# A change to a kernel

A Trainium2 kernel in Tile. Each change is traced through the code before it is run; then its result is given, and at the end why.

## The inputs

From the reference program:

~~~python
D_MODEL = 2048
BATCH = 1
SEQ = 256
DEPTH = 1
PLE_DIM = 256
D_FF = 5632
RET_HEADS = 8
RET_DK = 128
RET_DV = 256
RET_CHUNK = 128
RET_THETA = 10000.0
ATT_HEADS = 16
ATT_KV_HEADS = 4
ATT_DH = 64
WINDOW = 128
ATT_BLOCK = 128
ROPE_THETA = 500000.0
ROPE_DIMS = ATT_DH // 4
LN_EPS = 1e-5
GN_EPS = 1e-5
RET_QK = RET_HEADS * RET_DK
RET_V = RET_HEADS * RET_DV
ATT_Q = ATT_HEADS * ATT_DH
ATT_KV = ATT_KV_HEADS * ATT_DH
IN_SIZES = (RET_QK, RET_QK, RET_V, RET_V, ATT_Q, ATT_KV, ATT_KV, D_MODEL, D_MODEL)
D_IN = sum(IN_SIZES)
SPLIT_POINTS = tuple(int(v) for v in np.cumsum(IN_SIZES)[:-1])
kernel_name = "hybrid_retention_swa_sink_macaron_deepnorm"
_drawn_inputs = setup_inputs
def setup_inputs(seed: int = 0) -> dict:
    key = jax.random.key(seed)
    ks = jax.random.split(key, 20)
    f32 = jnp.float32
    beta = (8.0 * DEPTH) ** -0.25
    def nrm(k, shape, scale):
        return jax.random.normal(k, shape, f32) * scale
    x = jax.random.normal(ks[0], (BATCH, SEQ, D_MODEL), f32)
    p = jax.random.normal(ks[1], (DEPTH, BATCH, SEQ, PLE_DIM), f32)
    offset = jax.random.randint(ks[2], (BATCH, 1), 0, 4096, dtype=jnp.int32)
    positions = offset + jnp.arange(SEQ, dtype=jnp.int32)[None, :]
    ln_g = 1.0 + nrm(ks[3], (DEPTH, 4, D_MODEL), 0.02)
    ln_b = nrm(ks[4], (DEPTH, 4, D_MODEL), 0.02)
    w_ffn1_gu = nrm(ks[5], (DEPTH, D_MODEL, 2 * D_FF), D_MODEL ** -0.5)
    w_ffn1_down = nrm(ks[6], (DEPTH, D_FF, D_MODEL), beta * D_FF ** -0.5)
    w_in = nrm(ks[7], (DEPTH, D_MODEL, D_IN), D_MODEL ** -0.5)
    ret_gn_g = 1.0 + nrm(ks[8], (DEPTH, RET_V), 0.02)
    att_sinks = nrm(ks[9], (DEPTH, ATT_HEADS), 1.0)
    w_ret_out = nrm(ks[10], (DEPTH, RET_V, D_MODEL), RET_V ** -0.5)
    w_att_out = nrm(ks[11], (DEPTH, ATT_Q, D_MODEL), ATT_Q ** -0.5)
    w_mix_out = nrm(ks[12], (DEPTH, D_MODEL, D_MODEL), beta * D_MODEL ** -0.5)
    w_ffn2_gu = nrm(ks[13], (DEPTH, D_MODEL, 2 * D_FF), D_MODEL ** -0.5)
    w_ffn2_down = nrm(ks[14], (DEPTH, D_FF, D_MODEL), beta * D_FF ** -0.5)
    w_ple_gate = nrm(ks[15], (DEPTH, D_MODEL, D_MODEL), D_MODEL ** -0.5)
    w_ple_proj = nrm(ks[16], (DEPTH, PLE_DIM, D_MODEL), beta * PLE_DIM ** -0.5)
    return {"x": x, "p": p, "positions": positions, "ln_g": ln_g, "ln_b": ln_b,
            "w_ffn1_gu": w_ffn1_gu, "w_ffn1_down": w_ffn1_down, "w_in": w_in,
            "ret_gn_g": ret_gn_g, "att_sinks": att_sinks, "w_ret_out": w_ret_out,
            "w_att_out": w_att_out, "w_mix_out": w_mix_out, "w_ffn2_gu": w_ffn2_gu,
            "w_ffn2_down": w_ffn2_down, "w_ple_gate": w_ple_gate, "w_ple_proj": w_ple_proj}
def setup_inputs(seed=0):
    import zlib
    import numpy as np
    out = dict(_drawn_inputs(seed))
    spreads = {}
    factors = {}
    for name, (base, spread) in spreads.items():
        noise = np.random.default_rng([zlib.crc32(name.encode()), seed]).standard_normal(out[name].shape)
        drawn = base * np.exp(spread * noise) if base else spread * noise
        out[name] = __import__('jax').numpy.asarray(drawn.astype(out[name].dtype))
    for name, factor in factors.items():
        out[name] = (out[name] * factor).astype(out[name].dtype)
    return out
~~~

## The kernel

This version passes the check below. Parts that the changes do not touch are left out, as marked.

~~~python
from contextlib import ExitStack
import concourse.bass as bass
import concourse.tile as tile
from concourse import mybir
from concourse._compat import with_exitstack
from concourse.masks import make_identity
F32 = mybir.dt.float32
F32R = mybir.dt.float32r
I32 = mybir.dt.int32
U16 = mybir.dt.uint16
AF = mybir.ActivationFunctionType
ALU = mybir.AluOpType
PSUM = bass.MemoryType.PSUM
P = 128
S = 256
# ... lines 16 to 21 left out
LN_EPS = 1e-5
GN_EPS = 1e-5
KD = D // P
# ... lines 25 to 29 left out
FRONT_PAIRS = 3
# ... lines 31 to 35 left out
LATE = {"f1": 9, "f2": 6}
SEVEN_DOWN = (6, 7, 8, 9)
DOWN = {
    "f1": ("TTPTTPPSTSTSPSTSPSPSPP", "PTSTSTSPSPSPSPSPSPPPPP"),
    "f2": ("TTPTTPSTSTSPSTSPSPSPSP", "PTSTSTSPSPSPSPSPSPPPPP"),
# ... lines 41 to 48 left out
def layer(ctx: ExitStack, tc: tile.TileContext, io):
# ... lines 50 to 52 left out
    big = ctx.enter_context(tc.tile_pool(name="big", bufs=1))
    slots = ctx.enter_context(tc.tile_pool(name="slots", bufs=SLOTS))
    small = ctx.enter_context(tc.tile_pool(name="small", bufs=3))
    dram = ctx.enter_context(tc.tile_pool(name="dram", bufs=1, space=bass.MemoryType.DRAM))
# ... lines 57 to 59 left out
    def banks(name):
        return [bank(name + str(j)) for j in range(2)]
    def slot(shape, dt, name):
        return slots.tile(shape, dt, tag="slot", name=name)
    def half(name):
        return slot([P, 2, 256], F32, name)
    plan = []
    def chunk_of(key):
        name, at = key[0], key[1:]
# ... lines 69 to 80 left out
    class Chunk:
        def __init__(self, key, pieces=1, queue=None):
            src = chunk_of(key)
            self.key, self.paired = key, key[0].endswith("_gu") or key[0][-1] == "2"
            self.name = "_".join(map(str, key))
# ... lines 86 to 90 left out
        def make_hi(self):
            self.hi, self.lo = (slot(list(self.raw.shape), F32R, w + self.name) for w in "hl")
        def make_part(self, at):
            split(self.hi[:, :, at], self.lo[:, :, at], self.raw[:, :, at])
        def begin(self):
            self.hi = slot(list(self.raw.shape), F32R, "h" + self.name)
            act.copy(self.hi, self.raw)
        def end(self):
            self.lo = slot(list(self.raw.shape), F32R, "l" + self.name)
            dve.tensor_tensor(self.lo, self.raw, self.hi, ALU.subtract)
        def transfer(self):
            self.lo = slot(list(self.raw.shape), F32R, "l" + self.name)
            act.mul(self.lo, self.raw, -1.0)
            pool.dma_start(self.lo, self.raw.bitcast(F32R), accum_op=ALU.add)
# ... lines 105 to 110 left out
        def columns(self, kk):
            return self.of(self.hi, kk), self.of(self.lo, kk)
    class Unit:
        begun, begins, lead = False, 1, 1
    class Single(Unit):
# ... lines 116 to 118 left out
        def load(self, **how):
            self.chunk = Chunk(self.key, **how)
        def begin(self):
            self.chunk.begin()
        def make(self):
            self.chunk.end()
    class Transferred(Single):
        lead = 3
        def begin(self):
            self.chunk.transfer()
        def make(self):
            self.chunk.begin()
# ... lines 131 to 166 left out
    class Prepared(Seven):
        loads, makes, keeps, time = 6, 3, 7, 21
        def load(self):
# ... lines 170 to 173 left out
            for w, v in zip(("hu", "lu", "hv", "lv"), put_by_sums.pop(self.key)):
# ... lines 175 to 187 left out
    def sums_ahead(items, wait, every):
# ... lines 189 to 194 left out
        for j, (key, _) in enumerate(items):
            a, b = pairs.pop()
# ... lines 197 to 223 left out
    def fill(must=False):
        while True:
# ... lines 226 to 231 left out
            first = loaded[0] if loaded else plan[0] if plan else None
            queued += sum(u.time for u in loaded)
            if plan and queued < room["far"] and plan[0].loads + first.makes <= left:
                u = plan.pop(0)
# ... lines 236 to 245 left out
    def make_next():
        u = loaded.pop(0)
# ... lines 248 to 251 left out
        for j, v in enumerate(loaded[:3]):
# ... lines 253 to 256 left out
    def take(key):
        if not ready:
            fill(True)
        u = ready.pop(0)
        assert u.key == key, (u.key, key)
        return u
    def done(u):
        room["used"] -= u.keeps
        fill()
    def slots_for_weights(n, ahead=45, far=90):
        room.update(slots=n, ahead=ahead, far=far)
# ... lines 268 to 272 left out
    def run_side(n=1):
        for _ in range(n):
            if side:
                side.pop(0)()
        if lazy and next(lazy[0], "end") == "end":
            lazy.pop(0)
    def features_chunk(key, n_k, rhs, ps):
        c, chunks = key[-1], n_k // 4
        u = take(key)
        hi, lo = u.chunk.hi, u.chunk.lo
        def high(kk):
            k = 4 * c + kk
            for f in range(2):
                pe.matmul(
                    ps[f], hi[:, kk, f * P : (f + 1) * P], rhs(k),
                    start=k == 0, stop=k == n_k - 1,
                )
        def low(kk):
            k = 4 * c + kk
            for f in range(2):
                pe.matmul(
                    ps[f][:, :S], lo[:, kk, f * P : (f + 1) * P], rhs(k)[:, :S],
# ... lines 295 to 306 left out
        done(u)
        run_side()
    def features_out(groups, n_k, rhs, before=None):
        for c in range(n_k // 4):
            if before is not None:
                before(c)
            for key, ps in groups:
                features_chunk(key + (c,), n_k, rhs, ps)
    class Sum:
        def __init__(self, ap, n):
            self.ap, self.n, self.left = ap, n, n
        def add(self, left, right):
            (ah, al), (bh, bl) = left, right
            o = self.ap
            if len(bh.shape) == 3:
                o = o.rearrange("p (g n) -> p g n", g=2)
            first = self.left == self.n
            self.left -= 1
            pe.matmul(o, al, bh, start=first, stop=False)
            pe.matmul(o, ah, bh, start=False, stop=False)
            pe.matmul(o, ah, bl, start=False, stop=self.left == 0)
    def half_of(a, t):
        return tuple(x[:, t * P : (t + 1) * P] for x in a)
    def tokens_chunk(chunk, k0, lhs, sums, ts, kks=(0, 1)):
        for kk in kks:
            for t in ts:
                sums[t].add(half_of(lhs(k0 + kk), t), chunk.columns(kk))
    def tokens_out(key, n_k, lhs, ps, n=512, before=None):
        nk = 1024 // n
        sums = [Sum(ps[t][:, :n], n_k) for t in range(2)]
        for c in range(n_k // nk):
            if before is not None:
                before(c)
            u = take(key + (c,))
            tokens_chunk(u.chunk, c * nk, lhs, sums, (0, 1), range(nk))
            done(u)
            run_side()
    def block_units(units, keys):
        for kind, p in units:
            if kind in "PT":
                plan.extend((Transferred if kind == "T" and n else Single)(keys(n, p)) for n in range(2))
            else:
                plan.append((Seven if kind == "S" else Prepared)(keys(0, p), keys(1, p)))
    def block(name, units, keys, lhs, forms, sums, fold, before=None, extra=None):
        sevens = [p for kind, p in units if kind not in "PT"]
        if sevens:
            p1, p6, p7, q5 = (Sum(b, len(sevens)) for b in extra or seven_banks(name))
        for j, (kind, p) in enumerate(units):
            if before is not None:
                before(j)
            if kind in "PT":
                for n in range(2):
                    u = take(keys(n, p))
                    tokens_chunk(u.chunk, 2 * p, lhs, [sums[t][n] for t in range(2)], (0, 1))
                    done(u)
                    run_side()
                continue
            u = take(keys(0, p))
            a11, a12 = (half_of(lhs(2 * p + e), 0) for e in range(2))
            a22 = half_of(lhs(2 * p + 1), 1)
            f5, f6, f7, f3 = forms(p)
            q2, q3, q4 = sums[0][0], sums[0][1], sums[1][0]
            steps = [
                (p1, a11, u.b11), (q2, a12, u.b21), (q3, f3, u.b22), (q5, f5, u.t1),
                (p7, f7, u.t3), (p6, f6, u.t2), (q4, a22, u.t4),
            ]
            if p == sevens[-1]:
                steps = [steps[j] for j in (0, 3, 5, 4, 1, 2, 6)]
            for to, left, right in steps:
                to.add(left, right)
            done(u)
            run_side()
            if p == sevens[-1]:
                fold(p1.ap, p6.ap, p7.ap, q5.ap)
    def seven_banks(name):
        return [bank(f"{name}s{j}") for j in range(4)]
    def seven_forms(full, hi, lo):
        a11, a21 = (full[:, 0::2, t * P : (t + 1) * P] for t in range(2))
        a12, a22 = (full[:, 1::2, t * P : (t + 1) * P] for t in range(2))
        raw = slot([P, 8, P], F32, "sums")
        f5, f6, f7, f3 = (raw[:, 2 * j : 2 * j + 2, :] for j in range(4))
        dve.tensor_tensor(f5, a21, a22, ALU.subtract)
        dve.tensor_tensor(f7, a11, a21, ALU.subtract)
        dve.tensor_tensor(f6, f5, a11, ALU.subtract)
        dve.tensor_tensor(f3, a12, f6, ALU.add)
        act.copy(hi, raw)
        along(0, lambda: dve.tensor_tensor(lo, raw, hi, ALU.subtract))
        return lambda e: [(hi[:, 2 * j + e, :], lo[:, 2 * j + e, :]) for j in range(4)]
    def whole(parts, name):
        full = slot([P, 4, S], F32, name)
        n = 4 // len(parts)
        for j, v in enumerate(parts):
            dve.tensor_tensor(full[:, n * j : n * j + n], v[:, :, :S], v[:, :, S:], ALU.add)
        return full
    def forms_of(parts, name):
        hi, lo = (slot([P, 8, P], F32R, name + w) for w in "hl")
        return seven_forms(whole(parts, name + "w"), hi, lo)
    def units_of(order, sevens, ahead=()):
        sevens, ahead = list(sevens), list(ahead)
        plain = [p for p in range(KD // 2) if p not in sevens + ahead]
        of = {"S": sevens, "D": ahead, "P": plain, "T": plain}
        return [(kind, of[kind].pop(0)) for kind in order]
    def block_sums(ps, units, n_k):
        s = sum(kind == "S" for kind, p in units)
        return [[Sum(ps[t][n], n_k - (2 * s if t and n else s)) for n in range(2)] for t in range(2)]
    def seven_common(p1, p6, p7, q5):
        e, w = slot([P, 2, 512], F32, "eve"), slot([P, 2, 512], F32, "evw")
        act.copy(e[:, 0], p1)
        dve.tensor_tensor(w[:, 0], e[:, 0], p6, ALU.add)
        dve.tensor_tensor(e[:, 1], w[:, 0], p7, ALU.add)
        dve.tensor_tensor(w[:, 0], q5, w[:, 0], ALU.subtract)
        dve.tensor_tensor(w[:, 1], q5, e[:, 1], ALU.subtract)
        return e, w
    def plan_features(keys, n_k):
        for c in range(n_k // 4):
            for key in keys:
                plan.append(Single(key + (c,)))
    def plan_tokens(key, n_k, nk=2):
        for c in range(n_k // nk):
            plan.append(Single(key + (c,)))
    def paired_out(key, n_k, lhs, ps, before=None):
        sums = [Sum(ps[t], n_k) for t in range(2)]
        for c in range(n_k // 2):
            if before is not None and c % 2 == 0:
                before(c // 2)
            u = take(key + (c,))
            tokens_chunk(u.chunk, 2 * c, lhs, sums, (0, 1))
            done(u)
            run_side()
    def held_out(steps, lhs, sums, of_columns, first_done, between, calm=2):
        kept = []
        for j, (key, k0, n) in enumerate(steps):
            u = take(key)
            kept.append(u)
            tokens_chunk(u.chunk, k0, lhs, [sums[t][n] for t in range(2)], (0,))
# ... lines 442 to 446 left out
            run_side()
            of_columns(0, j)
        first_done()
        for j, (key, k0, n) in enumerate(steps):
            for kk in range(2):
                tokens_chunk(kept[j].chunk, k0, lhs, [sums[t][n] for t in range(2)], (1,), (kk,))
                between(2 * j + kk + 1)
            done(kept[j])
# ... lines 455 to 516 left out
        at = slice(k0 % 8 * P, (k0 % 8 + nk) * P)
# ... lines 518 to 520 left out
        at = slice(k0 % 8 * P, (k0 % 8 + nk) * P)
# ... lines 522 to 525 left out
    def ln_turn(y, t, i, new, k0, nk, keep=None):
# ... lines 527 to 530 left out
        if keep is not None:
            full = keep[:, k0 % 4 : k0 % 4 + nk, t * P : (t + 1) * P]
            act.copy(full, ps)
            ps = full
        dst = new[:, k0 : k0 + nk, :]
        split(dst[:, :, t * P : (t + 1) * P], dst[:, :, S + t * P : S + (t + 1) * P], ps)
    class Norm:
        def __init__(self, cols, sums, combine, y, stats, i, eps, keepers, away, put_off):
            self.cols, self.sums, self.combine, self.y, self.stats = cols, sums, combine, y, stats
            self.i, self.eps, self.away, self.put_off = i, eps, away, put_off
            self.keep = {g: slot([P, 4, S], F32, f"keep{i}{g}") for g in keepers}
# ... lines 542 to 547 left out
        def sums_behind(self):
            while self.behind:
                self.columns(1, self.behind.pop(0))
# ... lines 551 to 563 left out
        def turn(self, t, c):
            args = self.y, t, self.i, self.new
# ... lines 566 to 568 left out
            if c == 0:
                for k0 in (0, 2):
                    ln_turn(*args, k0, 2, self.keep.get(c))
            else:
                ln_turn(*args, 4 * c, 4, self.keep.get(c))
        def follow(self, n, events):
            while events and events[0][0] == n:
                what = events.pop(0)[1]
# ... lines 577 to 586 left out
                else:
                    self.turned.append(what)
                    self.turn(*what)
        def run(self, steps, lhs, events, blks=(), calm=2):
            self.vectors = vectors.pop()
            table_of(AF.Sqrt)
            self.new = big.tile([P, KD, 512], F32R, tag="ht", name=f"ht{self.i}")
            per = len(steps) // len(self.cols)
            self.turned, events = [], list(events)
            def of_columns(t, j):
                if (j + 1) % per == 0 and (t or j + 1 < len(steps)):
                    if t:
                        self.behind.append(j // per)
                    else:
                        self.columns(t, j // per)
            held_out(steps, lhs, self.sums, of_columns, lambda: self.normal(0), lambda n: self.follow(n, events), calm)
            if blks:
                put_by(blks, lambda n: self.follow(2 * len(steps) + n, events))
            assert not events
        def part(self):
            parts = words_of(self.y[3].rearrange("p t n -> p (t n)"), f"ln{self.i}")
# ... lines 608 to 616 stand in the diff
        def put_away(self):
            if self.away is not None:
                for c in range(4):
                    sync.dma_start(self.away[c], self.y[c])
        def first(self, steps, lhs, sums, events):
            kept, events = [], list(events)
            for j, (key, k0, n) in enumerate(steps):
                u = take(key)
                kept.append(u)
                tokens_chunk(u.chunk, k0, lhs, [sums[t][n] for t in range(2)], (0,))
                fill()
                self.follow(j + 1, events)
            for j, (key, k0, n) in enumerate(steps):
                tokens_chunk(kept[j].chunk, k0, lhs, [sums[t][n] for t in range(2)], (1,))
                done(kept[j])
                self.follow(len(steps) + j + 1, events)
            assert not events and len(set(self.turned)) == 6
            self.put_away()
            table_of(AF.Silu if self.i < 2 else AF.Sigmoid)
    def block_stats(stats, y, col):
        for t in range(2):
# ... lines 638 to 649 left out
    def make_for_norm():
        if p_raws:
            raw, pt = p_raws.pop(), slot([P, 2, 512], F32R, "pt")
            split(pt[:, :, :S], pt[:, :, S:], raw)
            p_parts.append(pt)
    def put_by(blks, between):
        pt = p_parts.pop()
        lhs = lambda k: (pt[:, k, :S], pt[:, k, S:])
        done_blks = []
        for j, blk in enumerate(blks):
            u = take(("w_pp", blk, 0))
            ps = banks(f"pp{blk}")
            sums = [Sum(b, 2) for b in ps]
            for t in range(2):
                tokens_chunk(u.chunk, 0, lhs, sums, (t,))
                if t:
                    done(u)
                between(2 * j + t + 1)
            done_blks.append((blk, ps))
        for blk, ps in done_blks:
# ... lines 670 to 694 left out
    rows = {i: [dram.tile([P, 2, 512], F32, name=f"y{i}{c}") for c in range(4)] for i in range(2)}
# ... lines 696 to 730 left out
    def gu_units(name, j):
        if j == 0:
            return [("P", p) for p in range(KD // 2)]
        if name == "f2" and j in AHEAD:
            if j > 4:
                return units_of("PSDSSDSP", SEVEN, AHEAD[j])
            return units_of(*(("PPSDSDSP", SEVEN[:3]) if j % 2 else ("PPSSDSSP", SEVEN)), AHEAD[j])
        return units_of("PTSSTSST" if j >= LATE[name] else "PTSSPSST", SEVEN)
    def gu_keys(name, j):
        return lambda n, p: (name + "_gu", j, n, p)
    def down_units(name):
        n_held = HELD_PAIRS[name == "f2"]
        sevens = [2 * g + e for g in SEVEN_DOWN for e in range(2)]
        def ordered(kinds):
# ... lines 745 to 747 left out
            return [(kind, of[kind].pop(0)) for kind in kinds]
# ... lines 749 to 752 left out
    def plan_ffn(name):
        for j in range(KF // 4):
            block_units(gu_units(name, j), gu_keys(name, j))
        first, second, held = down_units(name)
        block_units(first, down_keys(name, 0))
        block_units(second, down_keys(name, 1))
        plan.extend(Single(down_keys(name, 1)(n, p)) for n in range(2) for p in held)
    def along(n, job):
        while len(side) <= n:
            side.append(idle)
        at = side[n]
        side[n] = job if at is idle else lambda: (at(), job())
# ... lines 765 to 771 left out
    def turn_words(parts, name):
        n = 2 * parts.shape[2] // P
        turns = slot([P, n, P], U16, name + "t")
        sync.dma_start_transpose(turns, parts.rearrange("p w n -> p (w n)"))
        return turns
    def join_words(raw, turns):
        words = raw.bitcast(U16).rearrange("p k (t n w) -> p w k t n", t=2, w=2)
        turns = turns.rearrange("p (w t k) n -> p w k t n", w=2, t=2)
        for w in range(2):
            act.copy(words[:, w], turns[:, w])
    def ffn(name, i, ht, norm, keep, residual, keepers, away):
        if i == 0:
            slots_for_weights(9)
        rhs = lambda k: (ht[:, k, :S], ht[:, k, S:])
        raws = []
        made = {}
        def forms(p):
            return made[p // 2](p % 2)
# ... lines 790 to 792 left out
        def turn(j, parts):
            turns = turn_words(parts, f"{name}{j}")
            later(4, lambda: join(j, turns))
        def join(j, turns):
            raw = slot([P, 4, S], F32, f"{name}a{j}")
            raws.append(raw)
            join_words(raw, turns)
        acts = {}
        def convert(g):
            hi, lo = (slot([P, 4, S], F32R, f"{name}a{w}{g}") for w in "hl")
            act.copy(hi, raws[g])
            along(0, lambda: dve.tensor_tensor(lo, raws[g], hi, ALU.subtract))
            acts[g] = hi, lo
        for j in range(KF // 4):
            extra = seven_banks(f"{name}{j}") if j and j % 2 == 0 else None
            pg, pu = banks(f"{name}g{j}"), banks(f"{name}u{j}")
# ... lines 809 to 815 left out
            sums = [[Sum((pg, pu)[n][t], n_of[t, n]) for n in range(2)] for t in range(2)]
            got = []
            if norm is not None and j == 0:
                front, units = units[:FRONT_PAIRS], units[FRONT_PAIRS:]
                steps = [(gu_keys(name, 0)(n, p), 2 * p, n) for _, p in front for n in range(2)]
                norm.first(steps, rhs, sums, (
                    (3, (1, 0)), (5, "more"), (5, (1, 1)), (7, (0, 2)), (8, (1, 2)), (9, "part"), (10, "go"),
                ))
                slots_for_weights(24)
            def before(u, j=j, offset=KD // 2 - len(units)):
                u += offset
                if j == 0 and norm is None and u % 2 == 0:
                    first_chunk(u // 2)
                    if u == 6:
                        slots_for_weights(24)
                    if u == 2:
                        load_constants()
                if j == 0 and u == 7:
                    for g in sorted({p // 2 for p in SEVEN}):
                        hi, lo = (slot([P, 8, P], F32R, f"{name}f{w}{g}") for w in "hl")
                        made[g] = seven_forms(keep[g], hi, lo)
                    if name == "f2":
                        g = AHEAD[1][0] // 2
                        made[g] = forms_of([ht[:, 4 * g : 4 * g + 4, :]], f"{name}f{g}")
                if name == "f2" and j in AHEAD and u == 0:
                    slots_for_weights(AHEAD_SLOTS - j)
                if j == KF // 4 - 1 and u in (4, 6):
                    convert(u // 2 - 2)
            block(f"{name}{j}", units, gu_keys(name, j), rhs, forms, sums, lambda *a: got.extend(seven_common(*a)), before, extra)
            if got:
                g, v = got
                for x, ps in ((g, pg), (v, pu)):
# ... lines 848 to 851 left out
            else:
                v = slot([P, 2, 512], F32, f"{name}v{j}")
                for t in range(2):
                    act.activation(v[:, t], pg[t], AF.Silu)
# ... lines 856 to 859 left out
        def others(n, ahead=45):
            slots_for_weights(SLOTS - 4 - n - (2 if lazy else 0), ahead, max(90, ahead + 12))
        lhs = lambda k: tuple(a[:, k % 4, :] for a in acts[k // 4])
        y = {}
        space = big.tile([P, 2 * len(SEVEN_DOWN), 8, P], F32R, tag="ht", name=name + "forms")
        made = {}
        first, second, held = down_units(name)
        n_of = {}
        for b, units in enumerate((first, second + [("P", p) for p in held])):
            s = sum(kind == "S" for kind, p in units)
            n_of[b] = {(t, n): KF - (2 * s if t and n else s) for t in range(2) for n in range(2)}
        def fold(b):
            def f(*a):
                e, w = seven_common(*a)
# ... lines 874 to 876 left out
        def before_unit(u):
            others(KF // 4 + 2 + sum(v <= u for v in CONVERT_AT) + (2 if u >= 10 else 0))
            if u in FORMS_AT:
                at = FORMS_AT.index(u)
                made[SEVEN_DOWN[at]] = seven_forms(raws[SEVEN_DOWN[at]], space[:, 2 * at], space[:, 2 * at + 1])
# ... lines 882 to 885 left out
        pn = [banks(f"{name}d{n}") for n in range(2)]
        sums = [[Sum(pn[n][t], n_of[0][t, n]) for n in range(2)] for t in range(2)]
        block(f"{name}d0", first, down_keys(name, 0), lhs, forms, sums, fold(0), before_unit)
# ... lines 889 to 891 left out
        for n in range(2):
            along(8 + 4 * n, lambda n=n: block_stats(stats, y, n))
        last_ahead = 136
        last = {}
        for at, (kind, p) in enumerate(second + [("P", p) for p in held]):
# ... lines 897 to 908 left out
        pt_ = [banks(f"{name}e{t}") for t in range(2)]
        sums = [[Sum(pt_[t][n], n_of[1][t, n]) for n in range(2)] for t in range(2)]
        block(f"{name}d1", second, down_keys(name, 1), lhs, forms, sums, fold(1), before_unit)
        slots_for_weights(27, last_ahead, last_ahead + 24)
# ... lines 913 to 915 left out
        norm = Norm((2, 3), sums, combine, y, stats, i, 4 * LN_EPS, keepers, away, (0, 3))
        if i < 2:
            events = ((8, (0, 0)), (10, (0, 1)), (11, (0, 2)), (12, "make"), (12, "make"), (12, "sums"))
            norm.run(steps, lhs, events, (0, 1), 4)
        else:
            norm.run(steps, lhs, ((9, (0, 0)), (11, (0, 1))))
        return norm
    def joined(ps, name, dst=None):
        lo = half(name + "lo")
        v = half(name + "v") if dst is None else dst
        for f in range(2):
            act.copy(lo[:, f], ps[f][:, S:])
            dve.tensor_tensor(v[:, f], ps[f][:, :S], lo[:, f], ALU.add)
# ... lines 929 to 939 left out
    GATE_UNITS = units_of("PPSSPSSP", (0, 1, 2, 3))
    RET_UNITS = units_of("PPPSPSPP", (0, 1))
    VALUE_UNITS = units_of("PPSSPSSP", (0, 1, 2, 3))
# ... lines 943 to 946 left out
    def plan_mixers():
        block_units([("P", p) for p in range(KD // 2)], outer_keys)
        block_units(VALUE_UNITS, value_keys)
        for grp in range(8):
            plan_features([("w_in_f", grp)], KD)
        for grp in range(8, 16, 2):
            plan_tokens(("w_in_f2", grp), KD)
        plan_tokens(("w_av",), KD, nk=4)
        for grp in (20, 16, 17, 18, 19):
            plan_features([("w_in_f", grp)], KD)
        for grp in range(21, 29, 2):
            plan_tokens(("w_in_f2", grp), KD)
        for b in range(2):
            block_units(GATE_UNITS, gate_keys(b))
        for j in range(0, 8, 2):
            plan_tokens(("w_att2", j), KD // 2)
        for b in range(2):
            block_units(RET_UNITS, ret_keys(b))
        for blk in range(4):
            plan_tokens(("w_mix", blk), KD)
# ... lines 967 to 971 left out
    def mixers(ht, norm, residual, keepers, away):
# ... lines 973 to 980 left out
        made = {}
        forms = lambda p: made[p // 2](p % 2)
        def mixer_block(name, units, keys, lhs):
            ps = [banks(name + w) for w in "ab"]
            got = []
            block(name, units, keys, lhs, forms, block_sums(ps, units, KD), lambda *a: got.extend(seven_common(*a)))
            for n in range(2):
                for t in range(2):
                    dve.tensor_tensor(got[n][:, t], got[n][:, t], ps[t][n], ALU.add)
            return got
        def values(blk, ps):
            hi, lo = (slot([P, 2, 512], F32R, f"rv{w}{blk}") for w in "hl")
            if isinstance(ps, list):
                for t in range(2):
                    split(hi[:, t], lo[:, t], ps[t])
            else:
                split(hi, lo, ps)
            rv[blk] = hi, lo
        ps = [banks("rv0"), banks("rv3")]
        sums = [[Sum(ps[n][t], KD) for n in range(2)] for t in range(2)]
        norm.first([(outer_keys(n, p), 2 * p, n) for p in range(FRONT_PAIRS) for n in range(2)], rhs, sums, (
            (5, (1, 0)), (6, (1, 1)), (8, (1, 2)), (8, "more"), (9, "part"), (10, "go"),
        ))
        slots_for_weights(24)
        for p in range(FRONT_PAIRS, KD // 2):
            if p in (4, 6):
                g = p // 2 - 2
                made[g] = forms_of([ht[:, 4 * g : 4 * g + 4, :]], f"rvf{g}")
            for n in range(2):
                u = take(outer_keys(n, p))
                tokens_chunk(u.chunk, 2 * p, rhs, [sums[t][n] for t in range(2)], (0, 1))
                done(u)
                run_side()
        for n in range(2):
            values(3 * n, ps[n])
        ahead = [(gu_keys("f2", j)(0, p), gu_keys("f2", j)(1, p)) for j in AHEAD for p in AHEAD[j]]
        slots_for_weights(22)
        for n, v in enumerate(mixer_block("rvs", VALUE_UNITS, value_keys, rhs)):
            values(1 + n, v)
        made.clear()
        slots_for_weights(14)
# ... lines 1022 to 1027 left out
        for grp in range(8):
            ps = banks(f"rqk{grp}")
# ... lines 1030 to 1037 left out
        keep = {}
        def ret1(h):
            def f():
# ... lines 1041 to 1048 left out
                keep["w", h] = s
            return f
        def ret1b(h):
            def f():
                s, parts = keep.pop(("w", h)), slot([P, 2, 384], F32R, f"rsp{h}")
                split(parts[:, 0], parts[:, 1], s)
                keep["s", h] = parts
            return f
        def ret2(h):
            def f():
                s = keep.pop(("s", h))
# ... lines 1060 to 1074 left out
                keep["m", h] = ps, mv
            return f
        def ret2b(h):
            def f():
                ps, mv = keep.pop(("m", h))
# ... lines 1080 to 1086 left out
                keep["o", h] = o
            return f
        def ret2c(h):
            def f():
                o = keep["o", h]
                dve.tensor_tensor(o, o, gate_v[h], ALU.mult)
            return f
        def ret3(h):
            def f():
                parts = slot([P, 2, 1024], U16, f"rw{h}")
                for e in range(2):
                    o = keep.pop(("o", h + e)).rearrange("p t n -> p (t n)").bitcast(U16)
# ... lines 1099 to 1101 left out
                along(3, lambda: ret3b(h, parts))
            return f
        def ret3b(h, parts):
            turns = turn_words(parts, f"r{h}").rearrange("p (w h t e) n -> p h w e t n", w=2, h=2, t=2)
            raw = slot([P, 2, 2, S], F32, f"rraw{h}")
            def join(e):
                words = raw[:, e].bitcast(U16).rearrange("p e (t n w) -> p w e t n", t=2, w=2)
                for w in range(2):
                    act.copy(words[:, w], turns[:, e, w])
            along(4, lambda: join(0))
            along(5, lambda: (join(1), ret3c(h, raw[:, 0])))
            along(6, lambda: ret3c(h + 1, raw[:, 1]))
        def ret3c(h, x):
            ret_t[h] = slot([P, 2, 512], F32R, f"rett{h}")
            for e in range(2):
                gk = gn[:, 2 * h + e : 2 * h + e + 1]
                hi, lo = ret_t[h][:, e, :S], ret_t[h][:, e, S:]
                act.mul(hi, x[:, e], gk)
                dve.scalar_tensor_tensor(lo, x[:, e], gk, hi, ALU.mult, ALU.subtract)
        both = lambda a, b: lambda: (a(), b())
        def two_heads(h, at=0):
# ... lines 1123 to 1126 left out
            for j, step in enumerate(steps):
                along(at + j, step)
        two_heads(0)
        lazy.append(sums_ahead(ahead[2:5], 2, 3))
        for h in range(0, HR, 2):
            ps = banks(f"rg{h}")
# ... lines 1133 to 1139 left out
            along(0, ret2c(h))
            along(1, ret2c(h + 1))
            along(2, ret3(h))
# ... lines 1143 to 1146 left out
        ps = banks("av")
# ... lines 1148 to 1150 left out
        def attention_features(grp):
            j = grp - 16
            ps = banks(f"aqk{j}")
# ... lines 1154 to 1160 left out
        def att1(m):
            def f():
                c = m // 4
                q, k = aq[c][:, m % 4, :], akv[:, c, :]
                ps = banks(f"as{m}")
# ... lines 1166 to 1182 left out
                keep["a", m] = s, nm, es
            return f
        def att1b(m):
            def f():
                s, nm, es = keep["a", m]
# ... lines 1188 to 1195 left out
                keep["b", m] = sm
            return f
        def att1c(m):
            def f():
                (s, nm, es), sm = keep.pop(("a", m)), keep.pop(("b", m))
# ... lines 1201 to 1206 left out
                keep["p", m] = s
            return f
        def att2(m):
            def f():
                s = keep.pop(("p", m))
                keep["w", m] = words_of(s.rearrange("p e n -> p (e n)"), f"a{m}")
            return f
        def att2b(m):
            def f():
                keep["t", m] = turn_words(keep.pop(("w", m)), f"a{m}")
            return f
        def att2c(m):
            def f():
                turns = keep.pop(("t", m)).rearrange("p (w k) n -> p w (k n)", w=2)
                pt = slot([P, 2, 384], F32, f"apt{m}")
                words = pt.rearrange("p e n -> p (e n)").bitcast(U16).rearrange("p (n w) -> p w n", w=2)
                for w in range(2):
                    act.copy(words[:, w], turns[:, w])
                keep["pt", m] = pt
            return f
        def att3(m):
            def f():
                pt = keep.pop(("pt", m))
                c = m // 4
                ps = banks(f"ao{m}")
# ... lines 1232 to 1245 left out
        at = [[] for _ in range(40)]
# ... lines 1247 to 1249 left out
        side.extend((lambda jobs=jobs: [f() for f in jobs]) for jobs in at)
        for grp in (18, 19):
            attention_features(grp)
        slots_for_weights(14)
        lazy.append(sums_ahead(ahead[5:7], 0, 2))
        sig = []
        for j in range(4):
            if j == 3:
                slots_for_weights(18)
            def before(c, j=j):
                if c == 0 and j >= 2:
                    g = j - 2
                    made[g] = forms_of([ht[:, 4 * g : 4 * g + 4, :]], f"gaf{g}")
            ps = banks(f"gt{j}")
            paired_out(("w_in_f2", 21 + 2 * j), KD, rhs, ps, before)
# ... lines 1265 to 1268 left out
        slots_for_weights(22)
# ... lines 1270 to 1284 left out
        def by_words(n):
            parts = words_of(sig[n].rearrange("p t n -> p (t n)"), f"mx{n}")
            along(3, lambda: by_turns(n, parts))
        def by_turns(n, parts):
            turns = turn_words(parts, f"mx{n}")
            raw = slot([P, 4, S], F32, f"mxraw{n}")
            along(4, lambda: join_words(raw, turns))
            along(5, lambda: [mixed(raw[:, e : e + 2]) for e in (0, 2)])
# ... lines 1293 to 1296 left out
        slots_for_weights(14)
        lazy.append(sums_ahead(ahead[7:8], 0, 2))
        for j in range(4):
            v = sig[4 + j]
            act.activation(v, v, AF.Sigmoid)
            pa = banks(f"ma{j}")
# ... lines 1303 to 1305 left out
            if j == 1:
                made[0] = forms_of(ret_t[:2], "mrf")
                slots_for_weights(20)
        for b in range(2):
# ... lines 1310 to 1316 left out
            if b == 0:
                for n in range(2):
                    along(1 + n, lambda n=n: by_words(n))
                continue
            side.append(idle)
            side.extend(lambda v=v, kk=kk: turned(v, kk) for v in sig[2 * b : 2 * b + 2] for kk in (0, 2))
# ... lines 1323 to 1325 left out
        lhs = lambda k: of_pairs(mix_t, k)
        slots_for_weights(16)
        lazy.append(sums_ahead(ahead[8:], 3, 2))
        for blk in range(3):
            if blk == 2:
                load_for_norm(1)
            ps = banks(f"mo{blk}")
            y[blk] = load_columns(residual, blk, "mixy")
            tokens_out(("w_mix", blk), KD, lhs, ps)
            for t in range(2):
                dve.scalar_tensor_tensor(y[blk][:, t], y[blk][:, t], ALPHA, ps[t], ALU.mult, ALU.add)
            block_stats(stats, y, blk)
        y[3] = load_columns(residual, 3, "mixy")
        ps = banks("mo3")
        sums = [[Sum(ps[t], KD)] for t in range(2)]
        make_for_norm()
        first = KD // 2 - HELD_MIX
        slots_for_weights(26, 112, 160)
        for c in range(first):
            u = take(("w_mix", 3, c))
            tokens_chunk(u.chunk, 2 * c, lhs, [sums[t][0] for t in range(2)], (0, 1))
            done(u)
            run_side()
        steps = [(("w_mix", 3, c), 2 * c, 0) for c in range(first, KD // 2)]
# ... lines 1350 to 1355 stand in the diff
            sl = y[blk][:, t]
            n = 512 // pieces
            for at in (slice(j * n, j * n + n) for j in range(pieces)):
                act.activation(sg[:, t, at], ps[:, at], AF.Sigmoid)
            for at in (slice(j * n, j * n + n) for j in range(pieces)):
                dve.tensor_tensor(sg[:, t, at], sg[:, t, at], pp[blk][:, t, at], ALU.mult)
            dve.scalar_tensor_tensor(sl, sl, ALPHA, sg[:, t], ALU.mult, ALU.add)
            dve.bn_stats(stats[:, t, blk, :], sl)
        def first_half(mv, rstd):
            for c in range(4):
                ln_normal(y, 0, mv, rstd, g, b, 4 * c, 4)
                sync.dma_start(io["out"][0, :P, c * 512 : c * 512 + 512], y[c][:, 0])
        vectors_by_row, scaled = {}, {}
        def rows_of_vectors():
            for c0, n in ((0, 1024), (1024, 512)):
                raw = slot([P, n], F32, f"lnraw{c0}")
                pool.memset(raw[:96], 0.0)
                for j, name in enumerate(("ln_b", "ln_g")):
                    for at in (0, 32, 64):
                        sync.dma_start(raw[at + j : at + j + 1], io[name][0, 3:4, c0 : c0 + n])
                v = slot([P, n], F32R, f"lnrow{c0}")
# ... lines 1377 to 1386 left out
        def last_half():
# ... lines 1388 to 1396 left out
            finish(3, pgs[1], sg, 1, 2)
# ... lines 1398 to 1405 left out
            pe.transpose(pt[:96, :P], two_rows, ident)
            busy(BUSY[1])
            st = small.tile([96, P], F32R, tag="plnst", bufs=1, name="plnst")
            act.copy(st, pt[:96, :P])
            last, at = y[3][:, 1], slice(512, 1024)
            out = io["out"][0, P : 2 * P]
            dve.scalar_tensor_tensor(last, last, mv[:, 0:1], g[1][:, at], ALU.subtract, ALU.mult)
            dve.tensor_tensor(st[64:96], pt[64:96, :P], st[64:96], ALU.subtract)
            for blk in range(3):
                pe.matmul(ps[blk], st[:66], vectors_by_row[blk], start=False, stop=True)
            for c in (0, 256):
                piece = last[:, c : c + 256]
                dve.scalar_tensor_tensor(piece, piece, rstd, b[1][:, 512 + c : 768 + c], ALU.mult, ALU.add)
                sync.dma_start(out[:, 1536 + c : 1792 + c], piece)
            for blk in range(3):
                sl = y[blk][:, 1]
                if blk != 1:
                    act.mul(sl, ps[blk], rstd)
                else:
                    dve.tensor_scalar(sl, ps[blk], rstd, None, ALU.mult)
                sync.dma_start(out[:, blk * 512 : blk * 512 + 512], sl)
# ... lines 1427 to 1448 stand in the diff
        pool.memset(two_rows, 0.0)
        ident_r = small.tile([P, P], F32R, tag="identr", bufs=1, name="identr")
        act.copy(ident_r, ident)
        along(4, rows_of_vectors)
        along(5, lambda: scale(0))
        along(7, lambda: scale(1))
        for blk in range(2, 4):
            pgs = banks(f"pg{blk}")
            sums = [Sum(b, KD) for b in pgs]
            sg = slot([P, 2, 512], F32, f"sg{blk}")
            key = ("w_pg", blk)
            if blk < 3:
                for c in range(KD // 2):
                    u = take(key + (c,))
                    tokens_chunk(u.chunk, 2 * c, lhs, sums, (0, 1))
                    done(u)
                    run_side()
                finish(blk, pgs[0], sg, 0)
                later(1, lambda blk=blk, pgs=pgs, sg=sg: finish(blk, pgs[1], sg, 1))
                later(6, lambda: scale(2))
                continue
            def first_done():
                finish(3, pgs[0], sg, 0)
                first_half(*ln_stats(stats[:, 0], 3, 0, LN_EPS))
            steps = [(key + (c,), 2 * c, 0) for c in range(KD // 2)]
            held_out(steps, lhs, [[s] for s in sums], lambda t, j: None, first_done, lambda n: None, 0)
# ... lines 1475 to 1482 left out
    def load_x_chunk(c):
        raw = slot([P, 4, S], F32, f"xraw{c}")
# ... lines 1485 to 1490 left out
        for at in parts:
            sync.dma_start(raw[:, at], io["xT"][c][:, at])
        for queue in (act, sync):
            u = plan.pop(0)
            u.load(pieces=2, queue=queue)
            u.chunk.make_hi()
            room["used"] += u.keeps
            ready.append(u)
        first, second = (u.chunk for u in ready)
        split_x(c, parts[0])
        first.make_part(first.parts[0])
        split_x(c, parts[1])
        first.make_part(first.parts[1])
        for at in second.parts:
            second.make_part(at)
        split_x(c, parts[2])
    def split_x(c, at):
        to = ht[:, 4 * c : 4 * c + 4, :][:, at]
        split(to[:, :, :S], to[:, :, S:], x_parts[c][:, at])
    def warm_up():
        ps = bank("warm")
        for _ in range(WARM):
            pe.transpose(ps[:, :P], ident, ident)
    with tc.manual_schedule():
        dve.memset(warm, 0.0)
        for eps, v in roots.items():
            dve.memset(v, 4.0 * eps)
        act.activation(warm, warm, AF.Silu)
        plan_ffn("f1")
        plan.extend(Single(("w_pp", blk, 0)) for blk in range(2))
# ... lines 1521 to 1534 stand in the diff
    import numpy as np
    import concourse.bacc as bacc
    from concourse.bass_utils import run_bass_kernel_spmd
    a = {k: np.asarray(v) for k, v in inputs.items()}
    put = np.ascontiguousarray
    def by_columns(w, n_k):
        k, n = w.shape
        return put(w.reshape(k // 512, 4, 128, n // 256, 256).transpose(3, 0, 2, 1, 4))
    def by_tokens(w, n=512):
        k, cols = w.shape
        nk = 1024 // n
        return put(w.reshape(k // (128 * nk), nk, 128, cols // n, n).transpose(3, 0, 2, 1, 4))
    def gu(w):
        return put(
            w.reshape(4, 4, 128, 2, FF // 256, 256).transpose(4, 3, 0, 2, 1, 5)
        )
    w_in = a["w_in"][0]
    rq, rk, rv, rg, aq, ak, av, gr, ga = np.split(
        w_in, np.cumsum([HR * DK, HR * DK, HR * DV, HR * DV, HA * DH, HKV * DH, HKV * DH, D]), axis=1
    )
# ... lines 1555 to 1581 left out
    arrays = {
# ... lines 1583 to 1604 left out
        "w_pg": by_tokens(a["w_ple_gate"][0]),
# ... lines 1606 to 1618 left out
~~~

## The check

Each version is built for the chip and then run in the instruction-level simulator with its race detector on. The run must end, and the outputs must be finite and agree with the reference within bounds. A version can fail by a data race, a semaphore race, a deadlock, NaN or inf, wrong values, a read of memory that it has not written, or a refusal by the build. The simulator fills memory that was never written with NaN and refuses most reads of bytes that still belong to an earlier tile. Tile gives a tile its slot at its first write; tiles of one tag take their slots in the order in which the code first writes them, while other ready work may be reordered; a deadlock over slots is found when the kernel is built. The race detector takes semaphore waits and drains, with what follows from them, as order. Queue order serves between TensorE's matmuls and transposes, except in the row-tile case below; on another engine it does not order a compute instruction's write after an earlier compute instruction's read, whatever the distance. It also counts as data races, when nothing orders them, two engines on one PSUM bank and 32-partition quadrant, reads included; two matmuls from different row tiles of one tiling mode into one bank and quadrant; and two Pool instructions in which different Q7 cores both read or both write the same 16 partitions, the cores being counted from each operand's start partition. A wait on an engine's compute instruction covers its earlier compute instructions. Most reads of SBUF or PSUM bytes last written under another tensor's name are refused, padding included.

## Change 1, to the kernel above

~~~diff
--- before.py
+++ after.py
@@ -608,9 +608,11 @@
             along(0, lambda: self.go_over(parts))
         def go_over(self, parts):
             turns = turn_words(parts, f"ln{self.i}")
-            along(2, lambda: self.join(turns))
+            along(1 if self.i == 2 else 2, lambda: self.join(turns))
         def join(self, turns):
             raw = slot([P, 4, S], F32, f"lnraw{self.i}")
+            if self.i == 2:
+                self.keep[3] = raw
             join_words(raw, turns)
             act.copy(self.new[:, 12:, :S], raw)
             along(0, lambda: dve.tensor_tensor(self.new[:, 12:, S:], raw, self.new[:, 12:, :S], ALU.subtract))
@@ -1350,6 +1352,12 @@
         norm = Norm((3,), sums, combine, y, stats, 1, LN_EPS, keepers, away, (0, 2))
         norm.run(steps, lhs, ((8, (0, 0)), (10, (0, 1)), (10, "sums"), (11, "make"), (12, "make")), (2, 3), 4)
         return norm
+    EMBED_UNITS = units_of("TTTTSSTS", (4, 5, 6))
+    embed_keys = lambda n, p: ("w_pg", n, p)
+    def plan_embedding():
+        block_units(EMBED_UNITS, embed_keys)
+        for blk in range(2, 4):
+            plan.extend((Transferred if c % 2 else Single)(("w_pg", blk, c)) for c in range(KD // 2))
     def embedding(ht, norm, y):
         stats = small.tile([P, 2, 4, 6], F32, tag="stats", name="plst", bufs=1)
         def finish(blk, ps, sg, t, pieces=1):
@@ -1427,22 +1435,32 @@
         lhs = lambda k: (ht[:, k, :S], ht[:, k, S:])
         for j in range(4):
             pp[j] = load_columns(pp, j, "ppr")
-        pair = [banks(f"pg{blk}") for blk in range(2)]
-        sums = [[Sum(pair[n][t], KD) for n in range(2)] for t in range(2)]
+        pair = [banks(f"pg{t}") for t in range(2)]
+        sums = block_sums(pair, EMBED_UNITS, KD)
         steps = [(("w_pg", n, p), 2 * p, n) for p in range(FRONT_PAIRS) for n in range(2)]
         norm.first(steps, lhs, sums, (
             (1, (0, 2)), (1, "sums"), (5, (1, 0)), (6, (1, 1)), (7, (1, 2)), (7, "more"), (8, "part"), (10, "go"),
         ))
+        slots_for_weights(20)
+        made, got = {}, []
+        def make_forms(c):
+            hi, lo = (slot([P, 8, P], F32R, f"pgf{w}{c}") for w in "hl")
+            made[c] = seven_forms(norm.keep.pop(c), hi, lo)
+        def before(u):
+            if EMBED_UNITS[FRONT_PAIRS + u][1] == 7:
+                make_forms(3)
+        make_forms(2)
+        block(
+            "pg", EMBED_UNITS[FRONT_PAIRS:], embed_keys, lhs, lambda p: made[p // 2](p % 2), sums,
+            lambda *a: got.extend(seven_common(*a)), before,
+        )
+        made.clear()
         slots_for_weights(24)
-        for p in range(FRONT_PAIRS, KD // 2):
-            for n in range(2):
-                u = take(("w_pg", n, p))
-                tokens_chunk(u.chunk, 2 * p, lhs, [sums[t][n] for t in range(2)], (0, 1))
-                done(u)
-                run_side()
-        sgs = [slot([P, 2, 512], F32, f"sg{blk}") for blk in range(2)]
-        for at, (blk, t) in enumerate(((0, 0), (1, 0), (0, 1), (1, 1))):
-            along(at, lambda blk=blk, t=t: finish(blk, pair[blk][t], sgs[blk], t))
+        def gated(n, t):
+            dve.tensor_tensor(got[n][:, t], got[n][:, t], pair[t][n], ALU.add)
+            finish(n, got[n][:, t], got[n], t)
+        for at, (n, t) in enumerate(((0, 0), (1, 0), (0, 1), (1, 1))):
+            along(at, lambda n=n, t=t: gated(n, t))
         run_side()
         g, b = ln_vectors(3)
         two_rows = small.tile([P, 96], F32, tag="plnm", bufs=1, name="plnm")
@@ -1521,14 +1539,12 @@
         plan_mixers()
         plan.extend(Single(("w_pp", blk, 0)) for blk in range(2, 4))
         plan_ffn("f2")
-        block_units([("P", p) for p in range(KD // 2)], lambda n, p: ("w_pg", n, p))
-        for blk in range(2, 4):
-            plan_tokens(("w_pg", blk), KD)
+        plan_embedding()
         kept = sorted({p // 2 for p in SEVEN})
         warm_up()
         norm = ffn("f1", 0, ht, None, x_parts, x_columns, (), rows[0])
         norm = mixers(norm.new, norm, rows[0], kept, rows[1])
-        norm = ffn("f2", 2, norm.new, norm, norm.keep, rows[1], (), None)
+        norm = ffn("f2", 2, norm.new, norm, norm.keep, rows[1], (2,), None)
         embedding(norm.new, norm, norm.y)
         assert not (plan or loaded or ready or side or lazy) and not room["used"]
 def kernel(**inputs):
~~~

### Trace

1. The diff, hunk by hunk.
- Norm: for `self.i == 2`, `join` is queued at `along(1` instead of 2, and its `raw` (slot [P,4,256] F32, 4 KiB) is stored as `self.keep[3]`.
- New `EMBED_UNITS`, `embed_keys` and `plan_embedding`: Seven, Single and Transferred units for `w_pg` blocks 0 and 1, and alternating Single/Transferred for blocks 2 and 3.
- `embedding`: `pair` becomes [t][n], sums come from `block_sums`, the weight budget is 20, forms for groups 2 and 3 are made, `block("pg", ...)` replaces the loop, and `gated` replaces direct `finish` from PSUM.
- Driver: `plan_embedding()` replaces the old planning, and the `f2` norm gets keepers `(2,)`.

2. Unit order. `units_of("TTTTSSTS", (4, 5, 6))`: `plain = [0,1,2,3,7]`, so the list is T0 T1 T2 T3 S4 S5 T7 S6. Is it taken in the planned order? `norm.first` takes (0,0),(1,0),(0,1),(1,1),(0,2),(1,2) as (n,p), which is what `block_units` planned for T0 to T2. `block` then takes T3 n=0,1; S4 as `keys(0,4)`; S5; T7 n=0,1; S6. `take` asserts the key, and every key agrees. Blocks 2 and 3 are planned c=0..7, as both loops take them.

3. Sum counts. `block_sums` has s=3 and KD=16: 13 for (0,0), (0,1) and (1,0), and 10 for (1,1).
- Front: 3 pairs × 2 k = 6 adds per sum. T3 and T7 add 4, giving 10.
- Each S unit adds one to `sums[0][0]`, `sums[0][1]` and `sums[1][0]`: 13. `sums[1][1]` stays at 10.
- The four Seven sums are made with `len(sevens)` = 3 and get 3 adds.

Every `stop` falls on the last add and every `start` on the first, so no group stays open or restarts.

4. Index swap. `Sum(ps[t][n])` with `pair[t][n]` puts token half t, column block n in that bank. `gated` adds `pair[t][n]` to `got[n][:, t]`, the same pairing as `mixer_block`. `finish(n, got[n][:, t], got[n], t)` then applies Sigmoid in place on [P,512], multiplies by `pp[n]` and updates `y[n]`. The column block matches key `("w_pg", n, p)`. The ACT operand is in SBUF and legal; the DVE add has one PSUM input and one SBUF input, within the limit of one PSUM tensor that the Trainium skill's PSUM page states.

5. Is `keep[2]` written whole before `make_forms(2)`? The f2 norm now builds `keep[2]`. Event (1,(0,2)) calls `ln_turn(*args, 8, 4, keep[2])`, writing `keep[:, 0:4, 0:128]`; event (7,(1,2)) writes columns 128:256. Both precede the end of `norm.first`, and `make_forms(2)` follows. All 4×256 elements are written under that name. `full` becomes the source of `split`, so the values are those of `ht` before splitting.

6. Does `keep[3]` exist when popped? `part` at event 8 queues `go_over` at side 0. What "go" does is left out, so two cases are tried.
- If it calls `run_side` once, `go_over` runs there and queues `join` at side[1]. T3 n=0 pops index 0; T3 n=1 runs `join`; the DVE low part runs after S4.
- If it does not, T3 n=0 runs `go_over`; T3 n=1 pops an idle entry; S4 runs `join`; S5 runs the low part.

`make_forms(3)` is called at u=3, where `EMBED_UNITS[6][1] == 7`, after S5. Both cases have stored `raw` by then. T7 reads `ht` k=14,15, high and low, and both parts are already emitted. With the old delay of 2, the second case would have run `join` after S5 and the low part only after T7 n=0, so the shorter delay matters there.

7. Form low parts. `make_forms(2)` queues `lo` by `along(0)`; T3 n=0 runs it before S4 reads it. `make_forms(3)` queues `lo` at u=3; T7 n=0 runs it before S6. `made[p // 2]` gives 2 for p=4,5 and 3 for p=6, with e=0,1,0. `full[:, 0::2]` and `full[:, 1::2]` index pairs inside the group, so e=0 is k=8,9 or k=12,13. These agree with `lhs(2p)` and `lhs(2p+1)`.

8. PSUM space. `extra` is None, so `seven_banks("pg")` takes four more banks beside the four of `pair`: eight in all. The turning banks of `norm.first` are already read by instructions issued earlier. At S6, `fold` runs `seven_common` immediately and reads the four, freeing them for `pg2`. `pair` is read by the `gated` jobs, the first at the explicit `run_side()`, the rest in block 2's early trips. No cycle shows: block 2's two banks come from the Seven four. Tile orders the engines per bank.

9. Slots. Each added tile is 4 KiB in the existing pool, so SBUF does not grow; the question is whether live tiles exceed `SLOTS`, whose value is left out. During the block there are budget 20, `y` and `pp` (8 if each is a slot), turned words, `lnraw2`, two forms and `sums`, about 33. The old code had 24 + 8 + 2 = 34. The danger is the instant after `norm.first`: its `done` calls refill under the earlier budget of 27, and lowering to 20 releases nothing. `make_forms(2)` then wants three tiles while `keep[2]` is live, up to about 40. Would that block? `keep[2]` is last read by those DVE operations, and T3's units come before S4's need, but the order of weight conversions on ACT is in left-out lines. The total cannot be formed, so the suspicion stays open without being shown.

10. Transferred units in new places. `transfer` writes `lo = -raw` on ACT, then a Pool DMA accumulates `raw`; `begin` writes `hi`. Accumulate belongs on the Pool queue, as the skill's DMA page says, and Tile waits for each write. `norm.first` and `held_out` read only `u.chunk` hi and lo, which both unit kinds provide. The final `assert` needs `room["used"]` at zero; each take still has one `done`. The side list loses three trips (7 in place of 10), but its norm and form jobs all run by T7.

11. Weighing. Orders, counts, indices and producers all agree. The riskiest new access is the read of `keep[3]` in `make_forms(3)`; it closes by `if EMBED_UNITS[FRONT_PAIRS + u][1] == 7` falling after `join` in both cases of step 6. The remaining exposure is a slot deadlock at `make_forms(2)`, possible but not established. The forecast is a pass.

Verdict before the run: it passes the check (chance of passing: 73 in 100).

### Result

The version passed the check.

## Why change 1 passed

A near version read memory that it had not written, or went out of bounds:

~~~text
RuntimeError: Attempt to read data for sbuf tensor pgfl3_19443 (id: 3806) accessed memory that's potentially conflicting with
  - hvw_pg_0_5_19257 (line 63, id: 3772)
~~~

From that version to this one:

~~~diff
--- before.py
+++ after.py
@@ -1448,5 +1448,5 @@
             made[c] = seven_forms(norm.keep.pop(c), hi, lo)
         def before(u):
-            if EMBED_UNITS[FRONT_PAIRS + u][1] == 6:
+            if EMBED_UNITS[FRONT_PAIRS + u][1] == 7:
                 make_forms(3)
         make_forms(2)
~~~

`make_forms(3)` calls `seven_forms`, which emits `act.copy(hi, raw)` at once but only queues the low part: `along(0, lambda: dve.tensor_tensor(lo, raw, hi, ALU.subtract))`. That write is emitted at the next `run_side()`.

`EMBED_UNITS[FRONT_PAIRS:]` runs T3, S4, S5, T7, S6. Only S6 reads group 3's forms, because `made[p // 2]` with p=6 gives 3. With `== 7`, `before(3)` queues the write ahead of T7, whose first `run_side()`, after n=0, emits it. S6 then reads a written `lo`.

With `== 6`, `before(4)` runs directly ahead of S6. In `block`, every `to.add(left, right)` of S6 precedes its `run_side()`, so the matmuls that take `al` from the forms read `lo` before any write. The near run's message names `pgfl3`, which is that tile (`f"pgf{w}{c}"`, w=l, c=3), in conflict with `hvw_pg_0_5`, by its name a tile of S5, likely the earlier holder of the bytes. The rule, from the check's text, is that most reads of bytes still belonging to an earlier tile are refused; the order of emission comes from the code.

Group 2 is safe likewise: `make_forms(2)` precedes T3, whose `run_side()` emits its `lo` before S4.

On a chip. No chip run of this version is shown, and a pass in the simulator leaves that open.

The trace in hindsight. The forecast was right. Step 7 decided it: `make_forms(3)` "queues `lo` at u=3; T7 n=0 runs it before S6", exactly what the near version breaks. Step 11 credits the `== 7` line with falling after `join`; that holds, but `== 6` falls after `join` too, so the line's own work is the one in step 7. Recounted: sums of 13, 13, 13 and 10, and 7 trips against 10, agree with the code. Steps 6, 9 and 10 lean on left-out lines: what "go" does, the value of `SLOTS`, and the units' conversion order. The pass settles step 9's slot deadlock for this build.

To carry over. Where a helper emits one half of a result at once and queues the other half for the next `run_side()`, check that a `run_side()` falls between the helper's call and the first unit that reads the queued half.
